# A change to a kernel

A Trainium2 kernel in Tile. Each change is traced through the code before it is run; then its result is given, and at the end why.

## The inputs

From the reference program:

~~~python
D_MODEL = 2048
BATCH = 1
SEQ = 512
DEPTH = 1
GRID_W = 64
CTX_LEN = 256
EPS = 1e-6
N_MOD = 6
RW_HEAD_DIM = 64
RW_WIDTH = D_MODEL // 2
RW_HEADS = RW_WIDTH // RW_HEAD_DIM
DECAY_LORA = 64
AAA_LORA = 64
GATE_LORA = 160
LNX_EPS = 64e-5
RW_STATE_COLS = 2 * RW_WIDTH + 2 * DECAY_LORA + 2 * AAA_LORA
RW_COLS = RW_STATE_COLS + RW_WIDTH + GATE_LORA
RET_WIDTH = D_MODEL - RW_WIDTH
RET_HEADS = 8
RET_HEAD_DIM = RET_WIDTH // RET_HEADS
RET_CHUNK = 128
ROPE_BASE = 10000.0
RET_STATE_COLS = 2 * RET_WIDTH
RET_COLS = 4 * RET_WIDTH
P_IN = RW_COLS + RET_COLS
D_MIX = RW_WIDTH + RET_WIDTH
D_FF = 5632
kernel_name = 'hybrid_rwkv7_retention_convglu_dit'
_first_inputs = setup_inputs
~~~

The reference program's inputs, by name, type and shape:

~~~text
x: float32 [1, 512, 2048]
c: float32 [1, 2048]
ctx: float32 [1, 256, 2048]
c_ctx: float32 [2048]
w_ada: float32 [1, 2048, 12288]
b_ada: float32 [1, 12288]
norm_pre_mix: float32 [1, 2048]
norm_post_mix: float32 [1, 2048]
norm_pre_ffn: float32 [1, 2048]
norm_post_ffn: float32 [1, 2048]
w_in: float32 [1, 2048, 7584]
rw_conv: float32 [1, 3, 3488]
rw_w0: float32 [1, 2, 1024]
rw_w_up: float32 [1, 2, 64, 1024]
rw_a0: float32 [1, 2, 1024]
rw_a_up: float32 [1, 2, 64, 1024]
rw_g_up: float32 [1, 160, 1024]
rw_k_k: float32 [1, 1024]
rw_k_a: float32 [1, 1024]
rw_r_k: float32 [1, 16, 64]
rw_lnx_w: float32 [1, 1024]
rw_lnx_b: float32 [1, 1024]
w_out: float32 [1, 2048, 2048]
ffn_w_gate: float32 [1, 2048, 5632]
ffn_w_up: float32 [1, 2048, 5632]
ffn_conv: float32 [1, 3, 3, 5632]
ffn_conv_b: float32 [1, 5632]
ffn_w_down: float32 [1, 5632, 2048]
~~~

## The kernel

This version passes the check below. Parts that the changes do not touch are left out, as marked.

~~~python
import math
from contextlib import ExitStack
from itertools import chain
import numpy as np
import concourse.bass as bass
from concourse import mybir
F32 = mybir.dt.float32
F32R = mybir.dt.float32r
AF = mybir.ActivationFunctionType
ALU = mybir.AluOpType
PSUM = bass.MemoryType.PSUM
DRAM = bass.MemoryType.DRAM
D = 2048
KT = D // 128
L = 512
LC = 256
NP = 8
NH = 8
NF = 44
NQ = 4
FQ = NF // NQ
CDEC = math.exp(-0.5)
T_WD, T_AD, T_K, T_V, T_R, T_G0, T_RK, T_RV, T_RQ, T_RG = 16, 17, 0, 8, 18, 26, 27, 35, 43, 51
PK_K, PK_A, PR_K, PLNW, PLNB, PW0, PA0, PNPRE, PNPOST, PFPRE, PFPOST, PCONV, PBADA, PFCB, PFCW = range(15)
PLEN = [NP, NP, NP, NP, NP, 2 * NP, 2 * NP, KT, KT, KT, KT, 28 * 3, 96, NF, NF * 9]
POFF = np.concatenate([[0], np.cumsum(PLEN)]).tolist()
NPAR = POFF[-1]
EARLYC = 0.75
TILES = [4, 5, 3, 5, 4, 4, 4, 5, 5, 6, 5, 5, 4]
SRAW = 8
SW = 2
SPART = 9
SADA = 5
LOOK = 2
EARLY = 0.8
NT2 = 6
NTC = 6
NSV = 2
NW = 3
OUT = [0.0, 1.0]
ADAR = 0.9
ADAW = 3
ADA = 20
EV = 4
ORDER = ((False, 0), (True, 2), (True, 3), (True, 0), (True, 1), (False, 1), (False, 2), (False, 3))
LAG = 2
Y = {'p0': 2, 'p1': 1, 'd0': 4, 'd1': 1, 'd2': 2, 'b': 1, 's0': 1.2, 's1': 26, 's2': 2, 's3': 2, 'c0': 1, 'c1': 1, 'c2': 1.2, 'c3': 1.2, 'o1': 1, 'o2': 4}
class Obj:
    pass
def flat(ap):
    return ap.rearrange("p s t -> p (s t)")
def pull(steps, n=None):
    while n is None or n > 0:
        if next(steps, None) is None:
            return
        n = n and n - 1
def drain(steps):
    for _ in steps:
        pass
# ... lines 60 to 74 left out
def prep_time():
    return Y["p0"] + 4 * Y["p1"]
def fill_time(ctx):
    return 2 * (Y["d0"] + Y["d1"] + (1 if ctx else 2) * Y["d2"]) + 30 * Y["s0"] + Y["s1"] + Y["s2"] + Y["s3"] + (0 if ctx else Y["b"])
def chain_time(ctx):
    return 4 * (Y["c0"] + Y["c1"]) + 3 * Y["c2"] if ctx else 8 * (Y["c0"] + Y["c1"] + Y["c3"]) + Y["o1"] + Y["o2"]
class Kernel:
    def __init__(self, tc, a, out):
        self.tc, self.nc, self.a, self.out = tc, tc.nc, a, out
        self.es = ExitStack()
    def pool(self, es, name, bufs=1, **kw):
        return es.enter_context(self.tc.tile_pool(name=name, bufs=bufs, **kw))
    def bank(self):
        return self.ps_rw.tile([128, 512], F32, name="bank")
    def gbank(self):
        return self.ps_g.tile([128, 512], F32, name="gbank")
    def obank(self):
        return self.ps_out.tile([128, 512], F32, name="obank")
    def cbank(self):
        return self.ps_c.tile([128, 512], F32, name="bank")
    def t2(self):
        return self.work.tile([128, 520], F32, name="t2", bufs=self.nt2)
    def t2r(self):
        return self.work.tile([128, 520], F32R, name="t2", bufs=self.nt2)[:, 0:512]
    def t4(self):
        return self.work.tile([128, 1024], F32, name="t4", bufs=2)
    def t1(self):
        return self.work.tile([128, 256], F32, name="t1", bufs=2)
    def sv(self):
        return self.work.tile([128, 2, 2, 128], F32, name="sv", bufs=self.nsv)
    def w(self):
        return self.work.tile([128, 256], F32, name="w", bufs=self.nw)
    def part(self, src, pool, bufs, rawp=None):
        nc, w = self.nc, SW if rawp else self.wk
        n, m = src.shape[1:]
        raw = (rawp or self.wp).tile([128, w, 128], F32, name="raw", bufs=SRAW if rawp else self.rbufs)
        nc.sync.dma_start(raw[:, 0:n, 0:m], src)
        hi = pool.tile([128, w, 128], F32R, name="whi", bufs=bufs)
        lo = pool.tile([128, w, 128], F32R, name="wlo", bufs=bufs)
        nc.scalar.copy(hi[:, 0:n, 0:m], raw[:, 0:n, 0:m])
        nc.vector.tensor_tensor(lo[:, 0:n, 0:m], raw[:, 0:n, 0:m], hi[:, 0:n, 0:m].bitcast(F32), op=ALU.subtract)
        return hi[:, :, 0:m], lo[:, :, 0:m]
    def weights(self, src, nk, pool=None):
        for k0 in range(0, nk, self.wk):
            n = min(self.wk, nk - k0)
            hi, lo = self.part(src[:, k0:k0 + n], pool or self.wp, self.wbufs)
            for k in range(n):
                yield k0 + k, hi[:, k], lo[:, k]
    def gemm(self, src, nk, xh, xl):
        m = src.shape[2]
        ps = self.gbank()
        n = xh(0).shape[1]
        o = ps[0:m, 0:n]
        for k, hi, lo in self.weights(src, nk):
            self.nc.tensor.matmul(o, hi, xh(k), start=(k == 0), stop=False)
            self.nc.tensor.matmul(o, hi, xl(k), start=False, stop=False)
            self.nc.tensor.matmul(o, lo, xh(k), start=False, stop=(k == nk - 1))
        return o
    def stream(self, srcs):
# ... lines 134 to 136 left out
        def load():
            src = next(blocks, None)
            if src is not None:
                n, m = src.shape[1:]
                raw = self.wp.tile([128, w, 128], F32, name="raw", bufs=self.rbufs)
                nc.sync.dma_start(raw[:, 0:n, 0:m], src)
                raws.append((raw, n, m))
        def cut():
            if raws:
                raw, n, m = raws.pop(0)
                hi = self.wp.tile([128, w, 128], F32R, name="whi", bufs=self.wbufs)
                lo = self.wp.tile([128, w, 128], F32R, name="wlo", bufs=self.wbufs)
                nc.scalar.copy(hi[:, 0:n, 0:m], raw[:, 0:n, 0:m])
                nc.vector.tensor_tensor(lo[:, 0:n, 0:m], raw[:, 0:n, 0:m], hi[:, 0:n, 0:m].bitcast(F32), op=ALU.subtract)
                parts.append((hi, lo, n, m))
                load()
# ... lines 153 to 162 left out
    def split(self, src, hi, lo, bias=None):
        nc = self.nc
        if bias is None:
            nc.scalar.copy(hi, src)
            nc.vector.tensor_tensor(lo, src, hi.bitcast(F32), op=ALU.subtract)
        else:
            nc.scalar.activation(hi, src, AF.Identity, bias=bias)
            nc.vector.scalar_tensor_tensor(lo, src, bias, hi.bitcast(F32), op0=ALU.add, op1=ALU.subtract)
    def par(self, i, n=None):
        return self.prm[:, POFF[i]:POFF[i + 1]]
    def run(self):
        with ExitStack() as es:
            self.cp = self.pool(es, "const")
            self.dr = self.pool(es, "dram", space=DRAM)
            with ExitStack() as esw, ExitStack() as es1, ExitStack() as esx:
# ... lines 178 to 185 left out
                self.lo = [[kc.tile([128, LC], F32, name=f"{c}c") for c in ("tw", "ta")],
                           [self.dr.tile([2, 128, L], F32, name=c) for c in ("tw", "ta")]]
# ... lines 188 to 199 left out
            with ExitStack() as es1, ExitStack() as esy:
# ... lines 201 to 204 left out
                self.hh = [self.fp.tile([128, L], F32R, name=f"hh{k}") for k in range(KT)]
                self.hl = [self.fp.tile([128, L], F32R, name=f"hl{k}") for k in range(KT)]
# ... lines 207 to 222 left out
    def mixers(self, es, esw, esx, esc):
# ... lines 224 to 229 left out
        def fill(todo, *parts):
            nonlocal ada
            n, gone, done = sum(c for _, _, c in todo), 0, 0.0
            steps = chain.from_iterable(f() for _, f, _ in todo)
            for work, unit in parts:
                for t in work:
                    done += t * unit
                    while gone + 2 <= min(done, 1.0) * n:
                        t = next(steps)
                        pull(ada, (gone + t) // ADA - gone // ADA)
                        gone += t
            drain(steps)
        def take(n):
            nonlocal tiles
            todo, tiles = tiles[:n], tiles[n:]
            return todo
        nc_ = NP // 2
        prep = prep_time()
        B = self.context(0)
        drain(self.rw_prep(B))
        fill(take(TILES[0]), (self.rw_fill(B), 1 / fill_time(True)))
        for i in range(nc_):
            streams = [(self.rw_chain(B), chain_time(True), EARLYC)]
            if i + 1 < nc_:
                B = self.context(i + 1)
# ... lines 255 to 263 left out
        self.ul = self.work.tile([128, 2, 2, 128], F32R, name="ul")
        self.nc.gpsimd.memset(self.ul.bitcast(F32), 0.0)
        batches = [self.latent(p) for p in range(NP)]
        for B, after in zip(batches, batches[1:]):
            B.next = after
        B = batches[0]
        fill(take(TILES[nc_ + 1]), (chain(self.rw_prep(B), self.rw_fill(B)), 1 / (prep + fill_time(False))))
        def period(B, p):
            streams = [(chain(self.rw_chain(B), self.rw_out(B)), chain_time(False), EARLY)]
            if p + 1 < NP:
                B = batches[p + 1]
                streams.append((chain(self.rw_prep(B), self.rw_fill(B)), prep + fill_time(False), 1.0))
            return B, merge(*streams, lead=True)
# ... lines 277 to 284 left out
    def const(self, name, pool=None, dtype=F32):
        src = self.a[name]
        t = (pool or self.cp).tile(list(src.shape), dtype, name="c_" + name)
        self.nc.sync.dma_start(t, src)
        return t
    def setup(self):
        nc = self.nc
        self.cc = self.const("cc")
        self.prm = self.cp.tile([128, POFF[PFCB]], F32, name="prm")
# ... lines 294 to 296 left out
        self.ones = self.cp.tile([128, 32], F32, name="ones")
        nc.vector.memset(self.ones, 1.0)
        self.eps = self.cp.tile([128, 1], F32, name="eps")
        nc.vector.memset(self.eps, 1e-6)
        self.sc = self.cp.tile([128, KT, 2], F32, name="sc")
        nc.scalar.activation(self.sc, self.cc, AF.Silu)
        self.s1 = self.cp.tile([128, KT, 2], F32, name="s1")
        self.sh1 = self.cp.tile([128, KT, 2], F32, name="sh1")
        self.mod = self.cp.tile([128, 4, KT], F32, name="mod")
        self.conv_w = self.par(PCONV).rearrange("p (t w) -> p t w", w=3)
        self.states = self.dr.tile([NP, 64, 2, 128], F32, name="states")
        self.kv_c = self.dr.tile([2, NP, 128, LC], F32, name="kv_c")
        self.kvr = self.dr.tile([3, NP, 128, L], F32, name="kvr")
        self.ret_s = self.dr.tile([NH, 128, 2, 128], F32, name="ret_s")
        self.ret_t = self.dr.tile([4, NH, 128, L], F32, name="ret_t")
        self.sg = self.dr.tile([2, 128, L], F32, name="sg0"), self.dr.tile([96, L], F32, name="sg1")
        self.o_mix = self.dr.tile([NP, 128, L], F32, name="o_mix")
    def rw_setup(self):
# ... lines 315 to 323 left out
        self.kah = P.tile([128, NP], F32, name="kah")
        self.kam = P.tile([128, NP], F32, name="kam")
        self.w0h = P.tile([128, 2, NP], F32, name="w0h")
        self.a0h = P.tile([128, 2, NP], F32, name="a0h")
# ... lines 328 to 331 left out
        self.eps12 = P.tile([128, 1], F32, name="eps12")
        nc.vector.memset(self.eps12, 1e-12)
        self.epslnx = P.tile([128, 1], F32, name="epslnx")
        nc.vector.memset(self.epslnx, 64e-5)
    def ada_block(self, pool, src, tag="ada", bufs=3):
        nc = self.nc
        ps = self.bank()
        for k0 in range(0, KT, 4):
            w = pool.tile([128, 4, 256], F32, name=tag, bufs=bufs)
# ... lines 341 to 345 left out
        t = pool.tile([128, 256], F32, name=tag + "_t", bufs=2)
        nc.scalar.copy(t, ps[:, 0:256])
        pt = self.bank()
        for i in range(2):
            nc.tensor.matmul(pt[:, 2 * i:2 * i + 2], t[:, 128 * i:128 * i + 128], self.sel, start=True, stop=True)
        return pt
    def sums(self, ps, srcs, lhs, first=True, last=True):
        w = srcs[0].shape[1] // 4
        for i, src in enumerate(srcs):
            for q in range(4):
                self.nc.tensor.matmul(ps[32 * q:32 * q + 32, 0:w], lhs, src[:, q * w:(q + 1) * w],
                                      start=(first and i == 0), stop=(last and i == len(srcs) - 1))
    def inverse(self, pool, name, ps, n, m, scale, bias):
        nc, w = self.nc, n // 4
        r = pool.tile([128, 128], F32, name=name)[:, 0:w]
        nc.scalar.activation(r, ps[:, 0:w], AF.Sqrt, scale=scale, bias=bias)
        nc.vector.reciprocal(r, r)
        ps = self.bank()
        for q in range(4):
            for i in range(0, 128, m):
                row = 32 * q + i // 4
                nc.tensor.matmul(ps[i:i + m, q * w:(q + 1) * w], self.ident[:, row:row + 1].broadcast_to([128, m]), r, start=True, stop=True)
        return ps[:, 0:n]
    def rstd(self, pool, name, srcs, lhs, m, scale, bias):
        ps = self.bank()
        self.sums(ps, srcs, lhs)
        return self.inverse(pool, name, ps, srcs[0].shape[1], m, scale, bias)
    def start(self):
        nc, a, sp = self.nc, self.a, self.sp
        self.scw = sp.tile([128, KT, 32], F32, name="scw")
# ... lines 376 to 379 left out
        accs = [sp.tile([128, n], F32, name=f"acc{n}") for _, _, n, _ in kinds]
        for k in range(KT):
            for i, (pool, name, n, tag) in enumerate(kinds):
                t = pool.tile([128, n], F32, name=f"{tag}r{k}", tag=f"{tag}{k}")
                nc.sync.dma_start(t, a[name][:, k])
                sq = sp.tile([128, n], F32, name=f"sq{n}", bufs=2) if k else accs[i]
                if i and k % 3 == 1:
                    nc.gpsimd.tensor_tensor(sq, t, t, op=ALU.mult)
                else:
                    nc.scalar.activation(sq, t, AF.Square)
# ... lines 390 to 394 left out
        for i, (_, _, n, _) in enumerate(kinds):
            ps = self.rstd(sp, "rs", (accs[i], last[i]), self.ones, 128, 1.0 / D, self.eps)
            rs.append(sp.tile([128, n], F32, name=f"r{n}"))
            nc.scalar.copy(rs[i], ps)
        b = self.par(PBADA).rearrange("p (m k) -> p m k", m=6)
        npre = self.par(PNPRE)
# ... lines 401 to 404 left out
        def mod(k):
            pt = blocks[k] if k < LOOK else self.ada_block(sp, a["ada1"][k], bufs=SADA)
            nc.vector.tensor_scalar(self.sh1[:, k], pt[:, 0:2], b[:, 0, k:k + 1], None, op0=ALU.add)
            t = sp.tile([128, 2], F32, name="sc1", bufs=2)
            nc.vector.tensor_scalar(t, pt[:, 2:4], b[:, 1, k:k + 1], 1.0, op0=ALU.add, op1=ALU.add)
            nc.vector.tensor_scalar(self.s1[:, k], t, npre[:, k:k + 1], None, op0=ALU.mult)
            for i, (pool, n, c, his, los) in enumerate(((self.xc, LC, "c", self.xch, self.xcl), (self.xp, L, "x", self.xh, self.xl))):
                y = sp.tile([128, L], F32, name="y", bufs=2)[:, 0:n]
                nc.vector.scalar_tensor_tensor(y, xs[i][k], self.s1[:, k, 1 - i:2 - i], rs[i], op0=ALU.mult, op1=ALU.mult)
                his.append(pool.tile([128, n], F32R, name=f"{c}h{k}"))
                los.append(pool.tile([128, n], F32R, name=f"{c}l{k}", tag=f"{c}l{k}"))
                self.split(y, his[k], los[k], bias=self.sh1[:, k, 1 - i:2 - i])
# ... lines 417 to 433 left out
        def out(ctx, i):
            if i < 2:
                self.lora(ctx, i, pc[0][:, LC * i:LC * i + LC] if ctx else pl[i])
            else:
                self.rw_store(ctx, i - 2, 0, pc[1][:, LC * (i - 2):LC * (i - 2) + LC] if ctx else pl[i])
# ... lines 439 to 444 left out
    def proj(self, ctx):
        ps = self.gbank()
        for k in range(KT):
            hi, lo = next(self.wst)
            o = self.product(ctx, ps, hi, lo, k)
            if k < KT - 1:
                yield 1 if ctx else 2
        return o
    def product(self, ctx, ps, hi, lo, k):
        xh, xl = (self.xch, self.xcl) if ctx else (self.xh, self.xl)
        o = ps[0:hi.shape[1], 0:xh[0].shape[1]]
        self.nc.tensor.matmul(o, hi, xh[k], start=(k == 0), stop=False)
        self.nc.tensor.matmul(o, hi, xl[k], start=False, stop=False)
        self.done = self.nc.tensor.matmul(o, lo, xh[k], start=False, stop=(k == KT - 1))
        return o
    def both(self, i, p, bank):
        banks = self.gbank(), bank()
        for k0 in range(0, KT, 4):
            ws = [next(self.wst) for _ in range(4)]
            for ctx in (False, True):
                for k in range(4):
                    o = self.product(ctx, banks[ctx], *ws[k], k0 + k)
                    if k0 + k == KT - 1:
                        self.rw_store(ctx, i, p, o)
                    yield 1 if ctx else 2
    def behind(self, ins):
        if self.done is not None:
            self.tc.add_manual_dep(ins.ins, self.done.ins.name,
                                   mybir.DependencyInfo(mybir.DependencyClass.NoSync, mybir.DependencyReason.DATA), reason="order")
    def win(self, tile):
        return self.a["w_g1"] if tile is None else self.a["w_in"][tile]
    def conv3(self, ps, out, ci):
        nc = self.nc
        m, n = out.shape
        w = self.conv_w[0:m, ci]
        nc.scalar.activation(out, ps, AF.Copy, scale=w[:, 1:2])
        nc.vector.scalar_tensor_tensor(out[:, 1:n], ps[:, 0:n - 1], w[:, 0:1], out[:, 1:n], op0=ALU.mult, op1=ALU.add)
        nc.vector.scalar_tensor_tensor(out[:, 0:n - 1], ps[:, 1:n], w[:, 2:3], out[:, 0:n - 1], op0=ALU.mult, op1=ALU.add)
    def ev(self):
        return self.wp.tile([128, L], F32, name="ev", bufs=2)
    def lora(self, ctx, i, ps):
# ... lines 486 to 496 left out
        hi, lo = (self.sp.tile([128, L], F32R, name=c) for c in ("lohi", "lolo"))
# ... lines 498 to 502 left out
    def rw_store(self, ctx, i, p, ps):
        t = self.ev()[:, 0:(LC if ctx else L)]
        self.conv3(ps, t, (T_K, T_V, T_R)[i] + p)
        self.nc.sync.dma_start(self.kv_c[i, p] if ctx else self.kvr[i, p], t)
    def rw_load(self, ctx, i, groups):
        t = self.work.tile([128, 8, 64], F32, name="kvr"[i])
        for s0, n, p in groups:
            self.nc.sync.dma_start(flat(t[:, s0:s0 + n]), self.kv_c[i, p] if ctx else self.kvr[i, p])
        return t
    def context(self, b):
        B = Obj()
        B.groups = [(0, 4, 2 * b), (4, 4, 2 * b + 1)]
        B.r, B.first, B.next = None, True, None
        return B
    def tiles(self):
        def both(p, i):
            return ((T_K, T_V)[i] + p,), lambda: self.both(i, p, self.obank if p > 1 else self.bank), 3 * KT
        def rw(ctx, p, i):
            return ((T_K, T_V, T_R)[i] + p,), lambda: self.rw_proj(ctx, i, p), KT * (2 - ctx)
# ... lines 522 to 529 left out
    def rw_proj(self, ctx, i, p):
        ps = yield from self.proj(ctx)
        self.rw_store(ctx, i, p, ps)
        yield 1 if ctx else 2
    def latent_ret(self, h, i):
        nc = self.nc
        ps = yield from self.proj(False)
        t = self.ev()
        nc.scalar.activation(t, ps, AF.Silu if i == 3 else AF.Copy)
        nc.sync.dma_start(self.ret_t[i, h], t)
        yield 2
    def latent_gate(self, i):
        nc = self.nc
        m, ci = ((128, T_G0), (32, 27))[i]
        ps = yield from self.proj(False)
        t = self.ev()[0:m]
        self.conv3(ps, t, ci)
        nc.scalar.activation(t, t, AF.Sigmoid)
        hi, lo = (self.t2r()[0:m] for _ in range(2))
        self.split(t, hi, lo)
        for k, part in enumerate((hi, lo, hi)[:2 + i]):
            nc.sync.dma_start(self.sg[0][k] if i == 0 else self.sg[1][32 * k:32 * k + 32], part.bitcast(F32))
        yield 2
    def latent(self, p):
        B = Obj()
        B.groups = [(0, 8, p)]
        B.first = False
        B.r, B.raw, B.next = True, None, None
        return B
    def ret_context(self, h):
        nc = self.nc
        pk = yield from self.proj(True)
        k = self.ev()[:, 0:LC]
        nc.scalar.copy(k, pk)
        yield 1
        pv = yield from self.proj(True)
        v = self.ev()[:, 0:LC]
        nc.scalar.copy(v, pv)
        yield 1
        pt = self.obank()
# ... lines 570 to 572 left out
        vt = self.ev()[:, 0:256]
        nc.scalar.copy(vt, pt[:, 256:512])
        kt = self.ev()
        for c in range(2):
# ... lines 577 to 584 left out
        s = self.ev()[:, 0:256]
        nc.scalar.copy(s, ps[:, 0:256])
        nc.sync.dma_start(self.ret_s[h].rearrange("p d e -> p (d e)"), s)
    def ret_phase(self):
        nc = self.nc
        self.rope = self.rp.tile([128, 2, L], F32, name="rope")
        self.ys = [self.yp.tile([128, L], F32, name=f"y{c}") for c in range(KT)]
        def back():
            for k in range(NP):
                nc.sync.dma_start(self.ys[k], self.o_mix[k])
            for k in range(NP):
                self.split(self.ys[k], self.hh[k], self.hl[k])
        def out():
            yield OUT[0]
            for c in range(KT):
                ps = self.obank()
                yield from self.out_steps(ps, 0)
                nc.scalar.copy(self.ys[c], ps)
        heads = [self.retention(h) for h in range(NH)]
        pull(heads[0], 1)
# ... lines 605 to 608 left out
    def out_steps(self, ps, half):
        for k in range(8 * half, 8 * half + 8):
            hi, lo = next(self.wst)
            self.nc.tensor.matmul(ps, hi, self.hh[k], start=(k % 8 == 0), stop=False)
            self.nc.tensor.matmul(ps, hi, self.hl[k], start=False, stop=False)
            self.nc.tensor.matmul(ps, lo, self.hh[k], start=False, stop=(k % 8 == 7))
            yield OUT[1] / (8 * KT)
    def retention(self, h):
        nc, a, rp = self.nc, self.a, self.rp
        def tile(name, n=L, bufs=2):
            return rp.tile([128, n], F32, name=name, bufs=bufs)
        def ld(i, name, bufs=2):
            t = tile(name, bufs=bufs)
            nc.sync.dma_start(t, self.ret_t[i, h])
            return t
# ... lines 624 to 636 left out
        gam = tile("gam")
        nc.sync.dma_start(gam, a["rgam"][h:h + 1].broadcast_to([128, L]))
        st = tile("rst", 256).rearrange("p (d e) -> p d e", d=2)
        nc.sync.dma_start(st, self.ret_s[h])
        g = ld(3, "rg")
        yield 1
        pv = self.gbank()
        for c in range(4):
            nc.tensor.transpose(pv[:, c * 128:(c + 1) * 128], v[:, c * 128:(c + 1) * 128], self.ident)
        vt = tile("rvt").rearrange("p (c e) -> p c e", c=4)
        nc.scalar.copy(flat(vt), pv)
        rot = []
        for x, xs in raw:
            y = tile("rot", bufs=4)
            nc.vector.tensor_tensor(y, x, self.rope[:, 0], op=ALU.mult)
            t = tile("rtmp", bufs=1)
            nc.gpsimd.tensor_tensor(t, xs, self.rope[:, 1], op=ALU.mult)
            nc.vector.tensor_tensor(y, y, t, op=ALU.add)
            rot.append(y)
        q, k = rot
        qd = []
        for d in range(2):
            qd.append(tile("qd"))
            nc.gpsimd.tensor_tensor(qd[d], q, gam if d == 0 else gam[:, ::-1], op=ALU.mult)
        yield 1
        def score(c):
            ps = self.bank()
            nc.tensor.matmul(ps, k[:, c * 128:(c + 1) * 128], q, start=True, stop=True)
            t = tile("prob", bufs=4)
            nc.vector.tensor_tensor(t, ps, dec[:, 384 - 128 * c:896 - 128 * c], op=ALU.mult)
            return t
        py = self.gbank()
# ... lines 669 to 695 left out
    def ada_rest(self, pool, m, nk=2, bufs=3):
# ... lines 697 to 699 left out
        def load():
            if todo:
                j, k0 = todo.pop(0)
                ws.append(pool.tile([128, nk, 512], F32, name="adaw", bufs=bufs))
                nc.sync.dma_start(ws[-1], self.a["ada2"][m, j, :, k0:k0 + nk])
# ... lines 705 to 708 left out
        for j in range(KT // 4):
            acc = pool.tile([128, 512], F32, name="adacc", bufs=min(nk, 2))
# ... lines 711 to 729 left out
    def mix_out(self):
        nc, a, mp = self.nc, self.a, self.mp
        acc = mp.tile([128, L], F32, name="acc")
        ys = self.ys
        ada = self.ada_rest(mp, 2)
        for c in range(KT):
# ... lines 736 to 739 left out
            if c == 0:
                nc.gpsimd.tensor_copy(acc, sq)
            elif c < KT - 1:
                nc.vector.tensor_tensor(acc, acc, sq, op=ALU.add)
# ... lines 744 to 746 left out
        self.x1 = self.dr.tile([KT, 128, L], F32, name="x1")
        ps = self.bank()
        for c in range(KT):
            x = mp.tile([128, L], F32, name="xin", bufs=KT)
# ... lines 751 to 757 left out
        for c in range(KT):
            t = mp.tile([128, L], F32, name="ht", bufs=3)
# ... lines 760 to 766 left out
    def square(self, pool, src):
        sq = pool.tile([128, L], F32, name="sqs", bufs=3)
        self.nc.scalar.activation(sq, src, AF.Square)
        return sq
    def scale_add(self, y, g, r, x, c):
        self.nc.vector.scalar_tensor_tensor(y, y, g, r, op0=ALU.mult, op1=ALU.mult)
        (self.nc.gpsimd if c % 2 else self.nc.vector).tensor_tensor(y, y, x, op=ALU.add)
    def ffn(self):
        nc, a, qp = self.nc, self.a, self.qp
        prm = qp.tile([128, NF * 10], F32, name="fprm")
# ... lines 777 to 779 left out
        for i in range(2):
            gpad = qp.tile([128, 10, 66], F32, name=f"grid{i}")
            nc.gpsimd.memset(gpad, 0.0)
            grids.append(gpad)
        yacc = [qp.tile([128, L], F32, name=f"yf{c}") for c in range(KT)]
        xh, xl = (lambda k: self.hh[k]), (lambda k: self.hl[k])
        ss = qp.tile([128, L], F32, name="ss")
        ada = self.ada_rest(qp, 3, 1, 2)
        for q in range(NQ):
            dh = [qp.tile([128, L], F32R, name=f"dh{j}") for j in range(FQ)]
            dl = [qp.tile([128, L], F32R, name=f"dl{j}") for j in range(FQ)]
            for j in range(FQ):
                f = q * FQ + j
                pg = self.gemm(a["w_gate"][f], KT, xh, xl) if f else self.first[0]
                grid = grids[f % 2]
                nc.scalar.copy(grid[:, 1:9, 1:65], pg.rearrange("p (r c) -> p r c", c=64))
                acc = qp.tile([128, 8, 64], F32, name="cacc", bufs=2)
                nc.scalar.activation(acc, pg.rearrange("p (r c) -> p r c", c=64), AF.Identity, scale=cw[:, f, 4:5], bias=cb[:, f:f + 1])
                for i in (0, 1, 2, 3, 5, 6, 7, 8):
                    dy, dx = divmod(i, 3)
                    nc.vector.scalar_tensor_tensor(acc, grid[:, dy:dy + 8, dx:dx + 64], cw[:, f, i:i + 1], acc, op0=ALU.mult, op1=ALU.add)
                s = qp.tile([128, L], F32, name="sil", bufs=2)
                nc.scalar.activation(s, flat(acc), AF.Silu)
                pu = self.gemm(a["w_up_ffn"][f], KT, xh, xl) if f else self.first[1]
                hid = qp.tile([128, L], F32, name="hid", bufs=2)
                nc.vector.tensor_tensor(hid, pu, s, op=ALU.mult)
                self.split(hid, dh[j], dl[j])
                if q < 2:
                    pull(ada, 2)
            if q == 2:
                pull(ada)
            if q == NQ - 1:
                nc.scalar.activation(qp.tile([128, 1], F32, name="early"), self.eps, AF.Sqrt)
            for c in range(KT):
                ps = self.gemm(a["w_down"][q, c], FQ, lambda k: dh[k], lambda k: dl[k])
                if q == 0:
                    nc.scalar.copy(yacc[c], ps)
                else:
                    nc.vector.tensor_tensor(yacc[c], ps, yacc[c], op=ALU.add)
                if q == NQ - 1:
                    sq = self.square(qp, yacc[c])
                    if c == 0:
                        nc.gpsimd.tensor_copy(ss, sq)
                    elif c < KT - 1:
                        nc.vector.tensor_tensor(ss, ss, sq, op=ALU.add)
        r = self.rstd(qp, "rs", (ss, sq), self.ones, 128, 1.0 / D, self.eps)
        for c in range(KT):
            x = self.fp.tile([128, L], F32, name=f"hh{c}")
            nc.sync.dma_start(x, self.x1[c])
            self.scale_add(yacc[c], self.mod[:, 3, c:c + 1], r, x, c)
            nc.sync.dma_start(self.out[:, c], yacc[c])
    def rw_take(self, B):
        ctx = B.r is None
        B.k, B.v = (self.rw_load(ctx, i, B.groups) for i in range(2))
        if not ctx:
            B.r = self.rw_load(ctx, 2, B.groups)
            B.raw = self.t2()[:, 0:512].rearrange("p (d i c) -> p d i c", d=2, i=2)
            self.nc.sync.dma_start(B.raw, self.a["ups"][B.groups[0][2], :, 0:2])
    def rw_prep(self, B):
        nc, work = self.nc, self.work
        ctx = B.r is None
        if ctx or B.raw is None:
            self.rw_take(B)
        if ctx:
            up = {}
            for s0, n, p in B.groups:
                up[p] = work.tile([128, 2, 128], F32, name="up", bufs=2)
                for d in range(2):
                    nc.sync.dma_start(up[p][64 * d:64 * d + 64], self.a["ups"][p, 64 * d:64 * d + 64, d])
            def low(ps, d, i):
                for s0, n, p in B.groups:
                    r = slice(64 * d, 64 * d + 64)
                    nc.tensor.matmul(ps[:, s0 * 64:(s0 + n) * 64], up[p][r, i], self.lo[0][i][r], start=True, stop=True)
        else:
            raw = B.raw
            uh = work.tile([128, 2, 2, 128], F32R, name="uh")
            ul = self.ul
            nc.scalar.copy(uh, raw)
            for i in range(2):
                r = slice(64 * i, 64 * i + 64)
                nc.vector.tensor_tensor(ul[r, :, i], raw[r, :, i], uh[r, :, i].bitcast(F32), op=ALU.subtract)
            loras = []
            def load():
                if len(loras) < 4:
                    d, i = divmod(len(loras), 2)
                    loras.append(work.tile([128, L], F32R, name="lora", bufs=2))
                    nc.sync.dma_start(loras[-1].bitcast(F32), self.lo[1][i][d])
            load()
            load()
            def low(ps, d, i):
                t = loras[2 * d + i]
                nc.tensor.matmul(ps, uh[:, d, i], t, start=True, stop=False)
                nc.tensor.matmul(ps, ul[:, d, i], t, start=False, stop=True)
                load()
        sq = self.t2()
        for s0, n, p in B.groups:
            nc.scalar.activation(sq[:, s0 * 64:(s0 + n) * 64], flat(B.k[:, s0:s0 + n]), AF.Square, scale=self.k_k[:, p:p + 1])
        yield Y["p0"]
        n2 = self.rstd(work, "rs", (sq[:, 0:512],), self.blk, 64, 1.0, self.eps12)
        B.kkn = work.tile([128, 8, 64], F32, name="kkn")
        for s0, n, p in B.groups:
            nc.vector.scalar_tensor_tensor(flat(B.kkn[:, s0:s0 + n]), flat(B.k[:, s0:s0 + n]),
                                           self.k_k[:, p:p + 1], n2[:, s0 * 64:(s0 + n) * 64], op0=ALU.mult, op1=ALU.mult)
        B.sw, B.sa = [], []
        for d in range(2):
            pz = self.bank()
            low(pz, d, 0)
            s = self.t2()
            sv3 = s.rearrange("p (s t) -> p s t", t=65)
            z = 0 if d == 0 else 64
            nc.gpsimd.memset(sv3[:, :, z:z + 1], 0.0)
            sv = sv3[:, :, 1 - d:65 - d]
            for s0, n, p in B.groups:
                nc.scalar.activation(sv[:, s0:s0 + n], pz[:, s0 * 64:(s0 + n) * 64].rearrange("p (s t) -> p s t", t=64),
                                     AF.Tanh, bias=self.w0h[:, d, p:p + 1], scale=0.5)
            nc.vector.tensor_scalar(sv, sv, 1.0, None, op0=ALU.add)
            B.sw.append(s)
            yield Y["p1"]
            pz = self.bank()
            low(pz, d, 1)
            a = self.t2()
            for s0, n, p in B.groups:
                nc.scalar.activation(a[:, s0 * 64:(s0 + n) * 64], pz[:, s0 * 64:(s0 + n) * 64], AF.Tanh, bias=self.a0h[:, d, p:p + 1], scale=0.5)
            B.sa.append(a)
            yield Y["p1"]
    def rw_fill(self, B):
        nc, work = self.nc, self.work
        ctx = B.r is None
        B.tt = self.bw.tile([128, 16, 64], F32, name="tt")
        B.xa, B.bkt, B.rb, B.v_ = [[None] * 8, [None] * 8], [[None] * 8, [None] * 8], [[None] * 8, [None] * 8], [None] * 8
        B.nt = work.tile([128, 16, 64], F32, name="nt")
        B.lc = self.bw.tile([64, 8, 2, 2], F32, name="lc", bufs=1 if ctx else 2)
        B.kd = None
        for d in range(2):
            yield from self.rw_dir(B, d)
        pv = self.bank()
        for j in range(4):
            nc.tensor.matmul(pv[:, j * 128:(j + 1) * 128], flat(B.v[:, 2 * j:2 * j + 2]), self.centre, start=True, stop=True)
        pvv = pv.rearrange("p (j c) -> p j c", c=128)
        for i, (s0, n, t) in enumerate(B.vt):
            (nc.vector.tensor_copy if i else nc.scalar.copy)(t[:, 1:n:2], pvv[64:128, s0 // 2:(s0 + n) // 2])
            nc.scalar.copy(t[:, 0:n:2], pvv[0:64, s0 // 2:(s0 + n) // 2])
            for j in range(n):
                B.v_[s0 + j] = t[:, j]
        if not ctx:
            yield from self.rw_bonus(B)
        yield from self.rw_solve(B)
    def rw_bonus(self, B):
        nc, p = self.nc, B.groups[0][2]
        bt = B.kd[:, 0:512]
        nc.vector.scalar_tensor_tensor(bt, bt, self.r_k[:, p:p + 1], flat(B.r), op0=ALU.mult, op1=ALU.mult)
        yield Y["b"]
        pb = self.bank()
        nc.tensor.matmul(pb, self.ones_blk, bt, start=True, stop=True)
        nc.vector.tensor_tensor(bt, pb, flat(B.v), op=ALU.mult)
    def rw_dir(self, B, d):
        nc, work = self.nc, self.work
        ctx = B.r is None
        c = self.t2()
        s = B.sw[d]
        if d == 0:
            nc.vector.tensor_tensor_scan(c, self.smask, s, 0.0, op0=ALU.mult, op1=ALU.add)
        else:
            nc.vector.tensor_tensor_scan(c[:, ::-1], self.smask, s[:, ::-1], 0.0, op0=ALU.mult, op1=ALU.add)
        lam, ilam = self.t2(), self.t2()
        nc.scalar.activation(lam, c, AF.Exp, scale=-CDEC / 2)
        nc.scalar.activation(ilam, c, AF.Exp, scale=CDEC / 2)
        lv, iv = lam.rearrange("p (s t) -> p s t", t=65), ilam.rearrange("p (s t) -> p s t", t=65)
        linc, lprev = lv[:, :, 1 - d:65 - d], lv[:, :, d:64 + d]
        iinc = iv[:, :, 1 - d:65 - d]
        lend = lv[:, :, 64] if d == 0 else lv[:, :, 0]
        for s0, n, p in B.groups:
            o = B.lc[:, s0:s0 + n, d] if d == 0 else B.lc[:, s0:s0 + n, d][:, ::-1]
            for h in range(2):
                nc.gpsimd.tensor_copy(o[:, :, h], lend[64 * h:64 * h + 64, s0:s0 + n])
        a = B.sa[d]
        u = self.t2()
        for s0, n, p in B.groups:
            sl = slice(s0 * 64, (s0 + n) * 64)
            nc.scalar.activation(u[:, sl], a[:, sl], AF.Identity, scale=self.kah[:, p:p + 1], bias=self.kam[:, p:p + 1])
        kd = self.t2() if ctx or d else work.tile([128, 512], F32, name="kd", bufs=2)
        kdv = kd[:, 0:512].rearrange("p (s t) -> p s t", t=64)
        nc.vector.tensor_tensor(kd[:, 0:512], u[:, 0:512], flat(B.k), op=ALU.mult)
        if not ctx:
            if d == 0:
                B.kd = kd
            else:
                nc.gpsimd.tensor_tensor(B.kd[:, 0:512], B.kd[:, 0:512], kd[:, 0:512], op=ALU.add)
        bk = self.t4().rearrange("p (s c) -> p s c", c=128)
        nc.vector.tensor_tensor(bk[:, :, 64:128], kdv, iinc, op=ALU.mult)
        b = self.t2()
        nc.vector.scalar_tensor_tensor(b[:, 0:512], a[:, 0:512], 1.0, flat(B.kkn), op0=ALU.add, op1=ALU.mult)
        nc.vector.scalar_tensor_tensor(bk[:, :, 0:64], b[:, 0:512].rearrange("p (s t) -> p s t", t=64), -0.5, iinc, op0=ALU.mult, op1=ALU.mult)
        W, parts, bufs = (64, [(0, 8)], 2 - d) if ctx else (128, [(0, 4), (4, 4)][::1 - 2 * d], 3)
        mask = self.cmask[:, d, 0:W]
        nt = B.nt[64 * d:64 * d + 64].rearrange("p (s h) c -> p s h c", h=2)
        for s0, n in parts:
            sl = slice(s0, s0 + n)
            xa = self.bw.tile([128, n, 2, W], F32, name=f"xa{d}", bufs=2 if ctx else 3)
            own = xa[:, :, 0]
            nc.vector.tensor_tensor(own[:, :, 0:64], B.kkn[:, sl], lprev[:, sl], op=ALU.mult)
            rt = rb = None
            if not ctx or d == 0:
                rt = self.bw.tile([128, n, 128], F32, name=f"rt{d}", bufs=1 if ctx else 3)
            if not ctx:
                nc.vector.tensor_tensor(own[:, :, 64:128], B.r[:, sl], linc[:, sl], op=ALU.mult)
                rb = rt[0:64].rearrange("p s (h c) -> p s h c", h=2)
            if rt is not None and s0 == parts[-1][0]:
                B.vt = (B.vt if d else []) + [(s0, n, rt[64:128])]
            bkt = self.bw.tile([128, n, 128], F32, name=f"bkt{d}", bufs=bufs)
            hr = [slice(64 * h, 64 * h + 64) for h in range(2)]
            for q in range(n // 4):
                yield Y["d0"] if s0 + 4 * q == parts[0][0] else Y["d1"]
                pt = self.bank()
                for j in range(4):
                    nc.tensor.transpose(pt[:, j * 128:(j + 1) * 128], bk[:, s0 + 4 * q + j], self.ident)
                nc.scalar.copy(flat(bkt[:, 4 * q:4 * q + 4]), pt)
            nc.vector.tensor_copy(xa[0:64, :, 1], xa[64:128, :, 0])
            yield Y["d2"]
            banks = [self.bank() for _ in range(2)]
            for j in range(n):
                for h in range(2):
                    nc.tensor.matmul(banks[h][:, j * W:(j + 1) * W], bk[hr[h], s0 + j], own[hr[h], j], start=True, stop=True)
            for h in range(2):
                pv = banks[h].rearrange("p (u c) -> p u c", c=W)
                nc.vector.tensor_tensor(nt[:, sl, h], pv[0:64, :, 0:64], mask[0:64, None, 0:64].broadcast_to([64, n, 64]), op=ALU.mult)
                if not ctx:
                    nc.vector.tensor_tensor(rb[:, :, h], pv[0:64, :, 64:128], mask[0:64, None, 64:128].broadcast_to([64, n, 64]), op=ALU.mult)
                nc.vector.tensor_tensor(xa[64:128, :, h], pv[64:128], mask[64:128, None, :].broadcast_to([64, n, W]), op=ALU.mult)
            for j in range(n):
                B.xa[d][s0 + j], B.bkt[d][s0 + j] = xa[:, j], bkt[:, j]
                B.rb[d][s0 + j] = rb and rb[:, j]
    def rw_solve(self, B):
        nc, work = self.nc, self.work
        z = self.t4()
        for d in range(2):
            rows = slice(64 * d, 64 * d + 64)
            src = B.nt[rows].rearrange("p u (a t) -> p t a u", a=2)
            dst = z[rows].rearrange("p (i j) -> p i j" if d == 0 else "p (j i) -> p i j", i=32)
            nc.vector.transpose(dst.rearrange("p i (a u) -> p i a u", a=2), src)
        zz = z.rearrange("p (i j) -> p i j", i=32)
        nc.vector.memset(z[:, 0:1024:33], 1.0)
        for j in range(1, 31):
            n = 31 - j
            t = self.t1()[:, 0:n * j].rearrange("p (i c) -> p i c", c=j)
            nc.vector.tensor_tensor(t, zz[:, j + 1:32, j:j + 1].broadcast_to([128, n, j]), zz[:, j:j + 1, 0:j].broadcast_to([128, n, j]), op=ALU.mult)
            nc.vector.tensor_tensor(zz[:, j + 1:32, 0:j], zz[:, j + 1:32, 0:j], t, op=ALU.add)
            yield Y["s0"]
        tt, t2 = B.tt, self.t4().rearrange("p (u c) -> p u c", c=64)
        for src, dst in ((zz, tt), (z.rearrange("p (i j) -> p j i", i=32), t2)):
            nc.vector.transpose(dst.rearrange("p u (a t) -> p t a u", a=2), src.rearrange("p t (a u) -> p t a u", a=2))
        v1 = self.t2()[:, 0:512]
        yield Y["s1"]
        if B.next:
            self.rw_take(B.next)
        c0, c1, q = slice(0, 32), slice(32, 64), [slice(32 * i, 32 * i + 32) for i in range(4)]
        sides = ((tt, t2, q[0], c1, q[1], c0, q[0]), (t2, tt, q[3], c0, q[2], c1, q[3]))
        p1 = self.cbank()
        for u in range(16):
            for inv, tr, er, ec, pr, oc, xr in sides:
                mm = nc.tensor.matmul(p1[pr, u * 32:(u + 1) * 32], B.nt[xr, u, ec], tr[xr, u, oc], start=True, stop=True)
                if u == 0 and inv is tt:
                    self.behind(mm)
        for inv, tr, er, ec, pr, oc, xr in sides:
            nc.scalar.copy(v1[pr], p1[pr])
        yield Y["s2"]
        p2 = self.cbank()
        for u in range(16):
            for inv, tr, er, ec, pr, oc, xr in sides:
                nc.tensor.matmul(p2[er, u * 32:(u + 1) * 32], v1[pr, u * 32:(u + 1) * 32], inv[pr, u, ec], start=True, stop=True)
        for inv, tr, er, ec, pr, oc, xr in sides:
            nc.gpsimd.memset(tt[pr, :, oc], 0.0)
            if inv is not tt:
                nc.scalar.copy(tt[er, :, oc], inv[er, :, oc])
                nc.scalar.copy(tt[pr, :, ec], inv[pr, :, ec])
            nc.scalar.copy(tt[er, :, ec], p2[er].rearrange("p (u c) -> p u c", c=32))
        yield Y["s3"]
    def rw_chain(self, B):
        nc, work = self.nc, self.work
        ctx = B.r is None
        if not ctx:
            B.py = self.obank()
        cur = {}
        def load(st, slots, first):
            sv = self.sv()
            for d in range(2):
                nc.gpsimd.tensor_copy(sv[64:128, :, d], B.v_[slots[d]][:, None, :].broadcast_to([64, 2, 128]))
            return sv
        def outs(d, slots):
            return [B.py[64 * h:64 * h + 64, slots[d] * 64:slots[d] * 64 + 64] for h in range(2)]
        def solved(sv, slots, last):
            for d in range(2):
                o = outs(d, slots)
                for h in range(2):
                    nc.tensor.matmul(o[h], sv[0:64, 1, d, h * 64:h * 64 + 64], B.rb[d][slots[d]][:, h], start=False, stop=(last and d == 1))
        nsteps = B.groups[0][1]
        before = None
        for i in range(nsteps):
            last = i == nsteps - 1
            steps = []
            for s0, n, p in B.groups:
                st = s0 + i
                slots = (st, s0 + n - 1 - i)
                if i == 0:
                    sv = load(st, slots, True)
                    if B.first:
                        nc.gpsimd.memset(sv[0:64, 0], 0.0)
                    else:
                        nc.sync.dma_start(sv[0:64, 0], self.states[p])
                else:
                    sv = cur[p]
                steps.append((p, st, slots, sv))
            ws = []
            for p, st, slots, sv in steps:
                pw = self.cbank()
                for h in range(2):
                    q = slice(h * 64, h * 64 + 64)
                    for d in range(2):
                        nc.tensor.matmul(pw[64 * d:64 * d + 64, q], B.xa[d][slots[d]][:, h, 0:64], sv[:, 0, d, q], start=True, stop=True)
                ws.append(self.w())
                nc.scalar.copy(ws[-1][:, 0:128], pw[:, 0:128])
                if not ctx:
                    for d in range(2):
                        o = outs(d, slots)
                        for h in range(2):
                            nc.tensor.matmul(o[h], sv[:, 0, d, h * 64:h * 64 + 64], B.xa[d][slots[d]][:, h, 64:128], start=(i == 0 and d == 0), stop=False)
            yield Y["c0"]
            for (p, st, slots, sv), w in zip(steps, ws):
                pu = self.cbank()
                for h in range(2):
                    for d in range(2):
                        q, r = slice(h * 64, h * 64 + 64), slice(64 * d, 64 * d + 64)
                        nc.tensor.matmul(pu[r, q], B.tt[r, slots[d] * 2 + h], w[r, q], start=True, stop=True)
                for d in range(2):
                    nc.scalar.copy(sv[0:64, 1, d], pu[64 * d:64 * d + 64, 0:128])
                if before:
                    solved(*before, False)
                if not ctx:
                    before = sv, slots
            yield Y["c1"]
            for p, st, slots, sv in steps if ctx or not last else ():
                pn = self.cbank()
                for h in range(2):
                    q = slice(h * 64, h * 64 + 64)
                    for d in range(2):
                        nc.tensor.matmul(pn[64 * d:64 * d + 64, q], B.bkt[d][slots[d]][:, q], sv[:, 1, d, q], start=True, stop=True)
                t = self.w()[0:64]
                for d in range(2):
                    nc.vector.tensor_tensor(t[:, 128 * d:128 * d + 128], pn[64 * d:64 * d + 64, 0:128], sv[0:64, 0, d], op=ALU.add)
                if last:
                    dst = self.w().rearrange("p (d c) -> p d c", d=2)[0:64]
                else:
                    nx = load(st + 1, (slots[0] + 1, slots[1] - 1), False)
                    cur[p] = nx
                    dst = nx[0:64, 0]
                nc.vector.tensor_tensor(dst.rearrange("p d (h c) -> p (d h) c", h=2), t.rearrange("p (u c) -> p u c", c=64),
                                        B.lc[:, st].rearrange("p d h -> p (d h)")[:, :, None].broadcast_to([64, 4, 64]), op=ALU.mult)
                if last:
                    nc.sync.dma_start(self.states[p], dst)
            if not ctx:
                yield Y["c3"]
            elif not last:
                yield Y["c2"]
        if before:
            solved(*before, True)
    def rw_out(self, B):
        nc = self.nc
        p = B.groups[0][2]
        raw = self.w().rearrange("p (i c) -> p i c", i=2)
        nc.sync.dma_start(raw, self.a["upg"][p])
        up = self.work.tile([128, 3, 128], F32R, name="upgs")
        nc.scalar.copy(up[:, 0:2], raw)
        nc.vector.tensor_tensor(up[:, 2], raw[:, 0], up[:, 0].bitcast(F32), op=ALU.subtract)
        nc.vector.tensor_tensor(up[64:96, 1], raw[64:96, 1], up[64:96, 1].bitcast(F32), op=ALU.subtract)
        sd = self.t2()[:, 0:512]
        nc.scalar.activation(sd, B.py, AF.Square)
        yield Y["o1"]
        pr = self.rstd(self.work, "rs", (sd,), self.blk, 64, 1.0 / 64, self.epslnx)
        y = sd
        nc.scalar.activation(y, B.py, AF.Copy, scale=self.lnx_w[:, p:p + 1])
        nc.vector.tensor_tensor(y, y, pr, op=ALU.mult)
        nc.vector.scalar_tensor_tensor(y, y, self.lnx_b[:, p:p + 1], B.kd[:, 0:512], op0=ALU.add, op1=ALU.add)
        yield Y["o2"]
        g = [self.t2r(), self.t2r(), self.t2r()[0:96]]
        for t, src in zip(g, (self.sg[0][0], self.sg[0][1], self.sg[1])):
            nc.sync.dma_start(t.bitcast(F32), src)
        pg = self.bank()
        nc.tensor.matmul(pg, up[:, 0], g[0], start=True, stop=False)
        nc.tensor.matmul(pg, up[:, 2], g[0], start=False, stop=False)
        nc.tensor.matmul(pg, up[:, 0], g[1], start=False, stop=False)
        nc.tensor.matmul(pg, up[0:96, 1], g[2], start=False, stop=True)
        nc.vector.tensor_tensor(y, y, pg, op=ALU.mult)
        nc.sync.dma_start(self.o_mix[p], y)
def _constants():
    f = np.float32
    c = {}
    c["ident"] = np.eye(128, dtype=f)
    ob = np.kron(np.eye(2), np.ones((64, 64))).astype(f)
    c["ones_blk"] = ob
    c["centre"] = (np.eye(128) - ob / 64).astype(f)
    sel = np.zeros((128, 2), f)
    for q in range(4):
        sel[32 * q, 0] = sel[32 * q + 1, 1] = 1.0
    c["sel"] = sel
    c["blk"] = np.kron(np.eye(2), np.ones((64, 16))).astype(f)
    m = np.ones((8, 65), f)
    m[:, 0] = 0
    c["smask"] = np.ascontiguousarray(np.broadcast_to(m.reshape(1, 520), (128, 520)))
    i = np.arange(64)
    cm = np.zeros((128, 2, 128), f)
    for d, (s, t) in enumerate(((i[:, None], i[None]), (i[None], i[:, None]))):
        cm[:, d, 0:64] = np.tile(s < t, (2, 1))
        cm[:, d, 64:] = np.tile(s <= t, (2, 1))
    c["cmask"] = cm
    lg = np.log(1.0 - 2.0 ** (-5.0 - np.arange(NH, dtype=np.float64)))
    pos = np.arange(LC, dtype=np.float64)
    sc = 128.0 ** -0.5
    rd = np.zeros((128, NH, 4), f)
    for h in range(NH):
        fwd, bwd = np.exp((LC - 1 - pos) * lg[h]) * sc, np.exp(pos * lg[h]) * sc
        for k in range(2):
            rd[:, h, k] = fwd[128 * k:128 * k + 128]
            rd[:, h, 2 + k] = bwd[128 * k:128 * k + 128]
    c["rdec"] = rd
    x = np.abs(np.arange(896)[None, :] - 384 - np.arange(128)[:, None])
    c["rtab"] = (np.exp(x[None] * lg[:, None, None]) * sc).astype(f)
# ... lines 1206 to 1214 left out
def _layout(i):
    def cols(w):
        k, n = w.shape
        return np.ascontiguousarray(w.reshape(k // 128, 128, n // 128, 128).transpose(2, 1, 0, 3))
    def vec(v):
        return v.reshape(-1, 128).T
# ... lines 1221 to 1238 left out
    upg[0:96, 1] = np.tile(i["rw_g_up"][0][128:160], (3, 1))
# ... lines 1240 to 1249 left out
def kernel(**inputs):
# ... lines 1251 to 1256 left out
    aps = {k: nc.dram_tensor(k, v.shape, mybir.dt.from_np(v.dtype), kind="ExternalInput").ap() for k, v in arrays.items()}
    out = nc.dram_tensor("out", (128, KT, L), F32, kind="ExternalOutput").ap()
# ... lines 1259 to 1263 left out
~~~

## The check

Each version is built for the chip and then run in the instruction-level simulator with its race detector on. The run must end, and the outputs must be finite and agree with the reference within bounds. A version can fail by a data race, a semaphore race, a deadlock, NaN or inf, wrong values, a read of memory that it has not written, or a refusal by the build. The simulator fills memory that was never written with NaN and refuses most reads of bytes that still belong to an earlier tile. Tile gives a tile its slot at its first write; tiles of one tag take their slots in the order in which the code first writes them, while other ready work may be reordered; a deadlock over slots is found when the kernel is built.

## Change 1, to the kernel above

~~~diff
--- before.py
+++ after.py
@@ -994,7 +994,7 @@
                 for j in range(4):
                     nc.tensor.transpose(pt[:, j * 128:(j + 1) * 128], bk[:, s0 + 4 * q + j], self.ident)
                 nc.scalar.copy(flat(bkt[:, 4 * q:4 * q + 4]), pt)
-            nc.vector.tensor_copy(xa[0:64, :, 1], xa[64:128, :, 0])
+            nc.scalar.copy(xa[0:64, :, 1], xa[64:128, :, 0])
             yield Y["d2"]
             banks = [self.bank() for _ in range(2)]
             for j in range(n):
@@ -1002,7 +1002,7 @@
                     nc.tensor.matmul(banks[h][:, j * W:(j + 1) * W], bk[hr[h], s0 + j], own[hr[h], j], start=True, stop=True)
             for h in range(2):
                 pv = banks[h].rearrange("p (u c) -> p u c", c=W)
-                nc.vector.tensor_tensor(nt[:, sl, h], pv[0:64, :, 0:64], mask[0:64, None, 0:64].broadcast_to([64, n, 64]), op=ALU.mult)
+                nc.gpsimd.tensor_tensor(nt[:, sl, h], pv[0:64, :, 0:64], mask[0:64, None, 0:64].broadcast_to([64, n, 64]), op=ALU.mult)
                 if not ctx:
                     nc.vector.tensor_tensor(rb[:, :, h], pv[0:64, :, 64:128], mask[0:64, None, 64:128].broadcast_to([64, n, 64]), op=ALU.mult)
                 nc.vector.tensor_tensor(xa[64:128, :, h], pv[64:128], mask[64:128, None, :].broadcast_to([64, n, W]), op=ALU.mult)
~~~

### Trace

1. The diff, hunk by hunk.
 - Hunk 1, in `rw_dir`: the copy `xa[0:64, :, 1] <- xa[64:128, :, 0]` moves from `nc.vector.tensor_copy` to `nc.scalar.copy`. It touches the SBUF tag `xa0` or `xa1`; shapes and indices are unchanged.
 - Hunk 2, same function: the masked product into `nt[:, sl, h]` moves from `nc.vector` to `nc.gpsimd`. It reads `pv[0:64, :, 0:64]` and `mask[0:64, None, 0:64]`, and writes `B.nt`. No tag, semaphore or shape changes.

2. Hunk 1, operands. `xa = self.bw.tile([128, n, 2, W], F32, ...)`. For context, n = 8 and W = 64; for latent, n = 4 and W = 128. Source and destination are therefore [64, 8, 64] or [64, 4, 128], F32, one starting at partition 64 and the other at 0. Does a partition shift suit ScalarE? The printed code already does such a shift there: `nc.scalar.copy(sv[0:64, 1, d], pu[64 * d:64 * d + 64, 0:128])` with d = 1 reads partitions 64 to 127 and writes 0 to 63, though its source is PSUM. ScalarE has an SBUF read port and an SBUF write port, and both operands start on a quadrant boundary. The operand form shows nothing illegal.

3. Hunk 1, order and data. Source `xa[64:128, :, 0]` is the upper half of `own`, written by `nc.vector.tensor_tensor(own[:, :, 0:64], ...)` and, for latent, by the product into `own[:, :, 64:128]`. For context W = 64, so the first write fills it all. Could ScalarE read before VectorE has written? Both are tile accesses, so Tile inserts the read-after-write wait. Later, `nc.vector.tensor_tensor(xa[64:128, :, h], ...)` with h = 0 overwrites the source; that is a write after read, now across engines, tracked in the same way. The value is a plain F32 copy. This closes on the tracked dependency.

4. Hunk 2, where the operands live. `banks = [self.bank() for _ in range(2)]`, and `bank()` returns `self.ps_rw.tile([128, 512], F32, name="bank")`. The creation of `ps_rw` lies in omitted lines. Is it PSUM? `nc.tensor.matmul(banks[h][:, j * W:(j + 1) * W], bk[hr[h], s0 + j], own[hr[h], j], ...)` writes into it, and the Trainium skill's PSUM page states that TensorE has no SBUF write port, PSUM being its only output. So the bank must be PSUM for these matmuls to be legal at all. `pv = banks[h].rearrange("p (u c) -> p u c", c=W)` is only a view of that bank.

5. Trips by hand. First, context with d = 0 and `parts = [(0, 8)]`: n = 8, W = 64, and 8 × 64 = 512 columns fill one 2 KiB bank. At h = 0 the new instruction reads `pv[0:64, :, 0:64]`, which is [64, 8, 64] in PSUM, with an SBUF mask, and writes SBUF `nt`. At h = 1 the other bank is read, with the same placement. In latent, d = 0, parts (0, 4) then (4, 4): W = 128, 4 × 128 = 512 columns, and the read is [64, 4, 64] with step 128. The last trip, d = 1 with parts reversed, reads PSUM again. No branch skips the line, since it stands outside `if not ctx`.

6. Is a PSUM source allowed on GpSimd? The Trainium skill's PSUM page says GpSimd can neither read nor write PSUM, and that a GpSimd op with a PSUM operand fails the compiler back end's verifier. Could Tile reroute it? Only engine-agnostic ops get an engine chosen; `nc.gpsimd.tensor_tensor` names its engine. The kernel's other printed `nc.gpsimd` compute lines take SBUF operands, among them `lend` from `lam`, `B.kd`, `sv`, `tt`, `acc`, `sq`. In `rw_solve` the PSUM copies `p1` and `p2` go to `nc.scalar`. Nothing printed moves the bank's data to SBUF first, so the operand is illegal on every trip.

7. The other operands of that line. `mask` is a slice of `self.cmask`, read at partitions 0 to 63, and `nt` is `B.nt[64 * d:64 * d + 64]`; shapes agree at [64, n, 64]. The readers of `B.nt`, the `nc.vector.transpose` in `rw_solve` and its matmuls, would be tracked against GpSimd as against VectorE. No second fault arises.

8. Weighing. The ScalarE copy closes on Tile's tracked accesses and an ordinary F32 form. The GpSimd product has a PSUM input in its first emitted instance and in every later one, independent of schedule. An illegal engine and memory pairing is met when the instruction is built or verified, before any simulation could reach data. The forecast is a refusal by the build at the `nc.gpsimd.tensor_tensor` reading `pv`.

Verdict before the run: the build refuses it (chance of passing: 2 in 100).

### Result

The version was refused by the build.

~~~text
ValueError: I-2173 (InstTensorTensor): ins[0], tensor 'bank_2155', is in PSUM, which the Pool engine (nc.gpsimd) cannot read or write, and the compiler refuses it. Issue this instruction on nc.vector or nc.scalar, or give it a tensor in SBUF
  line 250, in mixers: fill(take(TILES[0]), (self.rw_fill(B), 1 / fill_time(True)))
  line 235, in fill: for t in work:
  line 914, in rw_fill: yield from self.rw_dir(B, d)
  line 1005, in rw_dir: nc.gpsimd.tensor_tensor(nt[:, sl, h], pv[0:64, :, 0:64], mask[0:64, None, 0:64].broadcast_to([64, n, 64]), op=ALU.mult)
~~~

## Trying a fix

Step 6 found this fault: the message's Pool engine reading PSUM tensor 'bank_2155' as ins[0] is the `nc.gpsimd.tensor_tensor` into `nt[:, sl, h]` at line 1005, fed by `pv`. That line alone must return to VectorE; the ScalarE copy of hunk 1 stays.

~~~diff
--- before.py
+++ after.py
@@ -1003,5 +1003,5 @@
             for h in range(2):
                 pv = banks[h].rearrange("p (u c) -> p u c", c=W)
-                nc.gpsimd.tensor_tensor(nt[:, sl, h], pv[0:64, :, 0:64], mask[0:64, None, 0:64].broadcast_to([64, n, 64]), op=ALU.mult)
+                nc.vector.tensor_tensor(nt[:, sl, h], pv[0:64, :, 0:64], mask[0:64, None, 0:64].broadcast_to([64, n, 64]), op=ALU.mult)
                 if not ctx:
                     nc.vector.tensor_tensor(rb[:, :, h], pv[0:64, :, 64:128], mask[0:64, None, 64:128].broadcast_to([64, n, 64]), op=ALU.mult)
~~~

The product again reads its one PSUM input on VectorE, as in the passing kernel, so the refusal goes. What remains new is the ScalarE copy from partitions 64 to 127 down to 0 to 63, in F32 with both sides in SBUF. Tile tracks its read and write, and no tile or slot is added. The small risk is a reordering that upsets slots or an operand rule the first refusal hid. Chance of passing: 94 in 100.

The patched version passed the check.

The run confirms that the refusal is gone and that the version with the ScalarE copy passes the check; it was not run on a chip. The patch cures the fault and adds no order. It gives up hunk 2, the product's move to GpSimd, and keeps hunk 1. "That line alone must return to VectorE" is too strong: the message also offers "a tensor in SBUF", so a copy of the bank's data there first was another way.

## Why change 1 failed

The deciding rule stands in the message, and the Trainium skill's PSUM page says the same: GpSimd cannot touch PSUM, neither to read nor to write. A matmul's output can be nowhere else, and a view of it stays there. Before the change the product ran on `nc.vector`, an engine that may read PSUM, with the bank as the product's one tensor input from there.

On a chip. The build refuses this version, so no program exists and nothing reaches a chip.

The trace in hindsight. The forecast was right. Steps 4 to 6 decided it, and they hold. The creation of `ps_rw` is in left-out lines, but step 4 derived its memory from the matmul output, and the message confirms it. Steps 2 and 3 left the ScalarE copy as sound; the patched version keeps that copy and passes, which settles it for the check.

To carry over. When an instruction is moved to `nc.gpsimd`, trace each operand view, the output's too, back to the tile it came from; if that tile is in PSUM, as it must be where a matmul writes it, the build refuses the instruction.
